# Overflow-block matmuls of the expert loop in quarter-width column tiles with a conditional second half, and the token scatter spread over both experts of a pair

A Trainium2 kernel in Tile, reviewed for correctness before it was run.

## The reference

~~~python
import math
import jax, jax.numpy as jnp
from jax import lax
import numpy as np
D_MODEL = 1024
BATCH = 1
SEQ = 256
DEPTH = 1
CONV_CH = 512
CONV_KERNEL = 31
ATTN_HEADS = 4
ATTN_HEAD_DIM = 64
ATTN_V_DIM = 2 * ATTN_HEAD_DIM
ATTN_WIDTH = ATTN_HEADS * ATTN_V_DIM
MIX_WIDTH = CONV_CH + ATTN_WIDTH
IN_COLS = 2 * CONV_CH + 3 * ATTN_WIDTH
N_EXPERTS = 32
TOP_K = 4
D_FF = D_MODEL
SWIGLU_LIMIT = 7.0
SWIGLU_ALPHA = 1.702
Q_BLOCK = 128
ROW_BLOCK = 256
N_MOD = 6
EPS = 1e-5
kernel_name = "hymba_conformer_diffattn_moe_adaln"
def rms_norm(x, g):
    xf = x.astype(jnp.float32)
    y = xf * lax.rsqrt(jnp.mean(xf * xf, axis=-1, keepdims=True) + EPS)
    return (y * g.astype(jnp.float32)).astype(x.dtype)
def layer_norm(x, g, b):
    xf = x.astype(jnp.float32)
    mu = jnp.mean(xf, axis=-1, keepdims=True)
    xc = xf - mu
    y = xc * lax.rsqrt(jnp.mean(xc * xc, axis=-1, keepdims=True) + EPS)
    return (y * g.astype(jnp.float32) + b.astype(jnp.float32)).astype(x.dtype)
def alibi_slopes(n_heads):
    return jnp.exp2(-8.0 * jnp.arange(1, n_heads + 1, dtype=jnp.float32) / n_heads)
def conformer_conv(u, conv_w, conv_b, ln_g, ln_b):
    a, g = jnp.split(u, 2, axis=-1)
    h = a * jax.nn.sigmoid(g)
    h = lax.conv_general_dilated(
        h, conv_w[:, None, :].astype(h.dtype), window_strides=(1,),
        padding=[(CONV_KERNEL // 2, CONV_KERNEL // 2)],
        dimension_numbers=("NWC", "WIO", "NWC"),
        feature_group_count=CONV_CH) + conv_b
    h = layer_norm(h, ln_g, ln_b)
    return jax.nn.silu(h)
def diff_attention(q, k, v, lam, subln_g, lam_init):
    B, S = q.shape[0], q.shape[1]
    n_blocks = S // Q_BLOCK
    scale = ATTN_HEAD_DIM ** -0.5
    slopes = alibi_slopes(ATTN_HEADS)[None, :, None, None, None]
    kpos = jnp.arange(S, dtype=jnp.float32)
    qb = q.reshape(B, n_blocks, Q_BLOCK, ATTN_HEADS, 2, ATTN_HEAD_DIM).transpose(1, 0, 2, 3, 4, 5)
    def block(args):
        q_blk, j = args
        s = jnp.einsum("bqhcd,bkhcd->bhcqk", q_blk, k).astype(jnp.float32) * scale
        qpos = (j * Q_BLOCK + jnp.arange(Q_BLOCK)).astype(jnp.float32)
        dist = jnp.abs(qpos[:, None] - kpos[None, :])
        p = jax.nn.softmax(s - slopes * dist, axis=-1)
        p = p[:, :, 0] - lam * p[:, :, 1]
        return jnp.einsum("bhqk,bkhe->bqhe", p.astype(v.dtype), v)
    o = lax.map(block, (qb, jnp.arange(n_blocks)))
    o = o.transpose(1, 0, 2, 3, 4).reshape(B, S, ATTN_HEADS, ATTN_V_DIM)
    o = rms_norm(o, subln_g) * (1.0 - lam_init)
    return o.reshape(B, S, ATTN_WIDTH)
def routed_experts(h, w_router, b_router, w_gate_up, b_gate_up, w_down, b_down):
    B, S, D = h.shape
    N = B * S
    t = h.reshape(N, D)
    logits = (t @ w_router + b_router).astype(jnp.float32)
    top_v, top_i = lax.top_k(logits, TOP_K)
    gates = jax.nn.softmax(top_v, axis=-1)
    A = N * TOP_K
    e_flat = top_i.reshape(A)
    order = jnp.argsort(e_flat)
    e_sorted = e_flat[order]
    tok_sorted = order // TOP_K
    gate_sorted = gates.reshape(A)[order]
    counts = jnp.bincount(e_flat, length=N_EXPERTS)
    padded = (counts + ROW_BLOCK - 1) // ROW_BLOCK * ROW_BLOCK
    start = jnp.cumsum(counts) - counts
    pend = jnp.cumsum(padded)
    pstart = pend - padded
    dest = pstart[e_sorted] + jnp.arange(A) - start[e_sorted]
    n_blocks = -(-A // ROW_BLOCK) + N_EXPERTS
    P = n_blocks * ROW_BLOCK
    buf_tok = jnp.zeros((P,), jnp.int32).at[dest].set(tok_sorted.astype(jnp.int32))
    buf_gate = jnp.zeros((P,), jnp.float32).at[dest].set(gate_sorted)
    blk_expert = jnp.minimum(
        jnp.searchsorted(pend, jnp.arange(n_blocks) * ROW_BLOCK, side="right"), N_EXPERTS - 1)
    def expert_block(args):
        tok, e = args
        xb = t[tok]
        gu = xb @ w_gate_up[e] + b_gate_up[e]
        g, u = jnp.split(gu, 2, axis=-1)
        g = jnp.minimum(g, SWIGLU_LIMIT)
        u = jnp.clip(u, -SWIGLU_LIMIT, SWIGLU_LIMIT)
        y = (u + 1.0) * (g * jax.nn.sigmoid(SWIGLU_ALPHA * g))
        return y @ w_down[e] + b_down[e]
    out = lax.map(expert_block, (buf_tok.reshape(n_blocks, ROW_BLOCK), blk_expert))
    out = out.reshape(P, D) * buf_gate[:, None].astype(out.dtype)
    y = jax.ops.segment_sum(out, buf_tok, num_segments=N)
    return y.reshape(B, S, D)
def setup_inputs(seed: int = 0) -> dict:
    key = jax.random.key(seed)
    ks = jax.random.split(key, 24)
    L, D, E = DEPTH, D_MODEL, N_EXPERTS
    n = lambda k, shape, s: jax.random.normal(k, shape, jnp.float32) * s
    return {
        "x": n(ks[0], (BATCH, SEQ, D), 1.0),
        "c": n(ks[1], (BATCH, D), 1.0),
        "w_ada": n(ks[2], (L, D, N_MOD * D), 0.5 * D ** -0.5),
        "b_ada": n(ks[3], (L, N_MOD * D), 0.02),
        "norm1_g": 1.0 + n(ks[4], (L, D), 0.02),
        "w_in": n(ks[5], (L, D, IN_COLS), D ** -0.5),
        "q_norm_g": 1.0 + n(ks[6], (L, ATTN_HEAD_DIM), 0.02),
        "k_norm_g": 1.0 + n(ks[7], (L, ATTN_HEAD_DIM), 0.02),
        "lambda_q1": n(ks[8], (L, ATTN_HEAD_DIM), 0.1),
        "lambda_k1": n(ks[9], (L, ATTN_HEAD_DIM), 0.1),
        "lambda_q2": n(ks[10], (L, ATTN_HEAD_DIM), 0.1),
        "lambda_k2": n(ks[11], (L, ATTN_HEAD_DIM), 0.1),
        "subln_g": 1.0 + n(ks[12], (L, ATTN_V_DIM), 0.02),
        "conv_w": n(ks[13], (L, CONV_KERNEL, CONV_CH), CONV_KERNEL ** -0.5),
        "conv_b": n(ks[14], (L, CONV_CH), 0.02),
        "conv_ln_g": 1.0 + n(ks[15], (L, CONV_CH), 0.02),
        "conv_ln_b": n(ks[16], (L, CONV_CH), 0.02),
        "w_out": n(ks[17], (L, MIX_WIDTH, D), MIX_WIDTH ** -0.5),
        "norm2_g": 1.0 + n(ks[18], (L, D), 0.02),
        "w_router": n(ks[19], (L, D, E), D ** -0.5),
        "b_router": n(ks[20], (L, E), 0.01),
        "w_gate_up": n(ks[21], (L, E, D, 2 * D_FF), D ** -0.5),
        "b_gate_up": n(ks[22], (L, E, 2 * D_FF), 0.02),
        "w_down": n(ks[23], (L, E, D_FF, D), D_FF ** -0.5),
        "b_down": n(jax.random.fold_in(key, 99), (L, E, D), 0.02),
    }
def reference(x, c, w_ada, b_ada, norm1_g, w_in, q_norm_g, k_norm_g, lambda_q1, lambda_k1,
              lambda_q2, lambda_k2, subln_g, conv_w, conv_b, conv_ln_g, conv_ln_b, w_out,
              norm2_g, w_router, b_router, w_gate_up, b_gate_up, w_down, b_down):
    B, S, D = x.shape
    for l in range(DEPTH):
        mod = jax.nn.silu(c) @ w_ada[l] + b_ada[l]
        shift1, scale1, gate1, shift2, scale2, gate2 = [m[:, None, :] for m in jnp.split(mod, N_MOD, axis=-1)]
        h = rms_norm(x, norm1_g[l]) * (1.0 + scale1) + shift1
        proj = h @ w_in[l]
        u_conv = proj[..., :2 * CONV_CH]
        q, k, v = jnp.split(proj[..., 2 * CONV_CH:], 3, axis=-1)
        q = rms_norm(q.reshape(B, S, ATTN_HEADS, 2, ATTN_HEAD_DIM), q_norm_g[l])
        k = rms_norm(k.reshape(B, S, ATTN_HEADS, 2, ATTN_HEAD_DIM), k_norm_g[l])
        v = v.reshape(B, S, ATTN_HEADS, ATTN_V_DIM)
        lam_init = 0.8 - 0.6 * math.exp(-0.3 * l)
        lam = (jnp.exp(jnp.sum(lambda_q1[l] * lambda_k1[l]).astype(jnp.float32))
               - jnp.exp(jnp.sum(lambda_q2[l] * lambda_k2[l]).astype(jnp.float32)) + lam_init)
        attn_out = diff_attention(q, k, v, lam, subln_g[l], lam_init)
        conv_out = conformer_conv(u_conv, conv_w[l], conv_b[l], conv_ln_g[l], conv_ln_b[l])
        mix = jnp.concatenate([conv_out, attn_out], axis=-1) @ w_out[l]
        x = x + gate1 * mix
        h2 = rms_norm(x, norm2_g[l]) * (1.0 + scale2) + shift2
        y = routed_experts(h2, w_router[l], b_router[l], w_gate_up[l], b_gate_up[l], w_down[l], b_down[l])
        x = x + gate2 * y
    return x
_drawn_inputs = setup_inputs
def setup_inputs(seed=0):
    import zlib
    import numpy as np
    out = dict(_drawn_inputs(seed))
    spreads = {}
    factors = {'norm1_g': 6.111,
     'q_norm_g': 8.0,
     'k_norm_g': 8.0,
     'lambda_q1': 3.524,
     'lambda_k1': 8.0,
     'lambda_q2': 8.0,
     'subln_g': 7.83,
     'conv_b': 8.0,
     'conv_ln_g': 8.0,
     'conv_ln_b': 8.0,
     'norm2_g': 3.878,
     'b_router': 4.593,
     'b_gate_up': 8.0,
     'b_down': 8.0}
    for name, (base, spread) in spreads.items():
        noise = np.random.default_rng([zlib.crc32(name.encode()), seed]).standard_normal(out[name].shape)
        drawn = base * np.exp(spread * noise) if base else spread * noise
        out[name] = __import__('jax').numpy.asarray(drawn.astype(out[name].dtype))
    for name, factor in factors.items():
        out[name] = (out[name] * factor).astype(out[name].dtype)
    return out
~~~

## The kernel before

This version passed the check below.

Parts that the change does not touch are left out, as marked.

~~~python
import concourse.bass as bass
import concourse.tile as tile
from concourse import mybir
F32 = mybir.dt.float32
BF = mybir.dt.bfloat16
I32 = mybir.dt.int32
AF = mybir.ActivationFunctionType
OP = mybir.AluOpType
AX = mybir.AxisListType
ET = mybir.EngineType
PSUM = bass.MemoryType.PSUM
T = 256
NT = 2
KD = 8
NE = 32
EPS = 1e-5
LAM0 = 0.2
SLOPES = [2.0 ** (-2 * (h + 1)) for h in range(4)]
PC = {}
_n = 0
for _name, _w in (("c", 8), ("n1", 8), ("n2", 8), ("bada", 48), ("cw", 124), ("cb", 4), ("lg", 4), ("lb", 4),
                  ("qg", 1), ("kg", 1), ("sg", 1), ("lam", 256), ("br", 32), ("wr", 256)):
    PC[_name] = (_n, _n + _w)
    _n += _w
NPAR = _n
def hybrid_layer(tc, xT_d, par_d, ada_d, win_d, wout_d, bgu_d, bdn_d, wgu_d, wdn_d, out_d):
    nc = tc.nc
    V, A, G, TE = nc.vector, nc.scalar, nc.gpsimd, nc.tensor
    opened = []
    def pool(**kw):
        p = tc.tile_pool(reuse_waits="tile", **kw)
# ... lines 32 to 42 left out
    par = mid.tile([128, NPAR], F32, name="par")
    nc.sync.dma_start(par, par_d)
    xT = cp.tile([128, KD, T], F32, name="xT")
# ... lines 46 to 52 left out
    def chunk(src, pl=ringA):
        t = pl.tile([128, 2048], F32, name="w")
        nc.sync.dma_start(t, src)
        return t
    ADA, WI, WO = {}, {}, {}
    def load_ada(s, q):
        ADA[s, q] = chunk(ada_d[s, q])
    pad = early.tile([128, 4, T + 31], F32, name="pad")
    acc = early.tile([128, 4, T], F32, name="acc")
    mean512 = early.tile([128, 128], F32, name="mean512")
    lp = early.tile([128, 2, 64], F32, name="lp")
    sq1 = early.tile([128, KD, T], F32, name="hT")
    qT = early.tile([128, 4, T], F32, name="qT")
    kT = early.tile([128, 4, T], F32, name="kT")
    alibi = early.tile([128, 4, NT, T], BF, name="alibi")
    bgu = early.tile([NE, 2048], F32, name="s8")
    vt = early.tile([128, NT, 512], F32, name="vt")
    b3m = early.tile([NE, 2048], BF, name="osb")
    dist = early.tile([128, NT, T], F32, name="sqq")
# ... lines 72 to 86 left out
    fold_w = [ringW.tile([128, 2048], F32, name="w") for i in range(2)]
# ... lines 88 to 91 left out
    dgrid = mid.tile([128, 128], I32, name="dgrid")
    G.iota(dgrid, pattern=[[1, 128]], base=0, channel_multiplier=-1)
    iota = cp.tile([128, T], F32, name="iota")
# ... lines 95 to 97 left out
    def rms_scale(ss, n, width, tag, between=lambda: None):
        m, r, t, u = [(cp if tag == "2" and i == 1 else mid).tile([128, width], I32 if i == 2 else F32, name=x + tag)
# ... lines 100 to 104 left out
        for i in range(3):
# ... lines 106 to 110 left out
            between()
        return r
    order = tc.manual_schedule(engines={ET.PE, ET.DVE, ET.Activation, ET.SP, ET.Pool})
    order.__enter__()
    zero = mid.tile([128, 512], BF, name="zero")
    V.memset(zero, 0.0)
    identf = cp.tile([128, 128], F32, name="identf")
# ... lines 118 to 121 left out
    fold = mid.tile([128, 32], F32, name="fold")
# ... lines 123 to 125 left out
    cwp = mid.tile([128, 4, 32], F32, name="cwp")
    V.memset(cwp[:, :, 31:], 0.0)
    quad = mid.tile([128, 1], F32, name="quad")
# ... lines 129 to 132 left out
    pcr = [ps_c.tile([128, 512], F32, name=f"cr{i}") for i in range(2)]
    for i in range(8):
        TE.matmul(pcr[i % 2], zero[:, 0:128], zero, start=True, stop=True)
    cs = mid.tile([128, KD], F32, name="cs")
# ... lines 137 to 139 left out
    crow = cp.tile([128, 1024], F32, name="crow")
    for h in range(2):
        for k in range(4):
            TE.transpose(pcr[h][:, k * 128:k * 128 + 128], cs[:, 4 * h + k:4 * h + k + 1].to_broadcast([128, 128]),
                         identf)
    for h in range(2):
        A.activation(crow[:, 512 * h:512 * h + 512], pcr[h], AF.Copy)
    modT = cp.tile([128, 6, KD], F32, name="modT")
    pcw = ps_c.tile([128, 4, 32], F32, name="ss")
# ... lines 149 to 152 left out
    cwr = mid.tile([128, 4, 4, 8], F32, name="cwr")
    A.activation(cwr.rearrange("p b j g -> p b (j g)"), pcw, AF.Copy)
    def make_folds(i):
        V.tensor_tensor(fold_w[i].rearrange("p (n b c) -> p n b c", b=4, c=32),
                        fold[:, None, None, :].to_broadcast([128, 16, 4, 32]),
                        cwr[:, :, 2 * i:2 * i + 2].rearrange("p b j g -> p (j g) b")[:, :, :, None]
                        .to_broadcast([128, 16, 4, 32]), OP.mult)
    make_folds(1)
    def mod(s, q, halves=(0, 1)):
# ... lines 162 to 165 left out
        if 1 not in halves:
            return
        m = modT[:, s, 2 * q:2 * q + 2]
        V.tensor_add(m, m, pc("bada", 8 * s + 2 * q, 8 * s + 2 * q + 2))
    for q in range(4):
        part = slice(2 * q, 2 * q + 2)
        A.activation(sq1[:, part], xT[:, part], AF.Square)
    ssr = ps_c.tile([128, T], F32, name="ss")
    for k in range(KD):
        g = k % 4 * 32
        TE.matmul(ssr[g:g + 32], mean512[:, 0:32], sq1[:, k], start=k < 4, stop=k > 3)
    ssrow = mid.tile([128, T], F32, name="ssrow")
    A.activation(ssrow, ssr, AF.Copy)
    ss1 = ps_c.tile([128, NT], F32, name="ss")
    for t in range(NT):
        TE.matmul(ss1[:, t:t + 1], ssrow[:, t * 128:t * 128 + 128], quad, start=True, stop=True)
    a1 = mid.tile([128, KD], F32, name="a1")
# ... lines 183 to 189 left out
    rb = ps_c.tile([128, T], F32, name="rb")
    for t in range(NT):
        TE.transpose(rb[:, t * 128:t * 128 + 128], r1[:, t:t + 1].to_broadcast([128, 128]), identf)
    hT = early.tile([128, KD, T], F32, name="hT")
    def norm_x(q):
        ks = slice(2 * q, 2 * q + 2)
        V.tensor_mul(hT[:, ks], xT[:, ks], rb[:, None, :].to_broadcast([128, 2, T]))
    def make_h(q):
        for k in range(2 * q, 2 * q + 2):
            if k % 2:
                A.activation(hT[:, k], hT[:, k], AF.Identity, scale=a1[:, k:k + 1], bias=modT[:, 0, k:k + 1])
            else:
                V.tensor_scalar(hT[:, k], hT[:, k], a1[:, k:k + 1], modT[:, 0, k:k + 1],
                                op0=OP.mult, op1=OP.add)
    pcv = [ps_c.tile([128, 2, T], F32, name=f"cv{j}") for j in range(4)]
    def conv_in(q, j):
        for g in range(2):
            for kk in range(2):
                k = 2 * q + kk
                o = kk * 1024 + g * 512 + j * 128
                TE.matmul(pcv[j][:, g], WI[0, q][:, o:o + 128], hT[:, k], start=k == 0 and g == 0,
                          stop=k == KD - 1, skip_group_check=True)
    JS = (2, 3, 1, 0)
    XS = {}
    def spread(j):
        XS[j] = early.tile([128, 4, T + 28], F32, name="xs", bufs=2)
        for b in range(4):
            px = ps_s.tile([128, T + 28], F32, name="pt", bufs=2)
            for i in range(4):
                TE.matmul(px[32 * i:32 * i + 32], identf[:, 32 * b:32 * b + 32],
                          pad[:, j, i:i + T + 28], start=True, stop=True)
            A.activation(XS[j][:, b], px, AF.Copy)
    def conv(j):
        pcn = ps_s.tile([128, T], F32, name="pc")
        for g in range(8):
            for b in range(4):
                o = (j % 2 * 8 + g) * 128 + b * 32
                TE.matmul(pcn[32 * b:32 * b + 32], fold_w[j // 2][:, o:o + 32], XS[j][:, b, 4 * g:4 * g + T],
                          start=g == 0, stop=g == 7)
        A.activation(acc[:, j], pcn, AF.Identity, bias=pc("cb", j))
    tiny = mid.tile([128, 1], F32, name="tiny")
    def table(f):
        A.activation(tiny, identf[:, 0:1], f)
    b3 = cp.tile([96, 2048], BF, name="b3")
    identb = mid.tile([128, 128], BF, name="identb")
    before = mid.tile([128, 128], BF, name="before")
    onesb = mid.tile([128, 128], BF, name="onesb")
    ehot = cp.tile([96, NE], BF, name="ehot")
    eh = early.tile([96, 3, NE], F32, name="eh")
    lam = mid.tile([128, 2], F32, name="lam")
    gq8 = mid.tile([128, 1], F32, name="gq8")
    sg8 = mid.tile([128, 1], F32, name="sg8")
    for q in range(4):
# ... lines 243 to 250 left out
        elif q == 1:
            for h in range(2):
                A.activation(alibi[:, h], dist, AF.Copy, scale=-SLOPES[h])
        elif q == 2:
            for h in range(2, 4):
                A.activation(alibi[:, h], dist, AF.Copy, scale=-SLOPES[h])
        else:
            table(AF.Sigmoid)
        for j in JS:
            conv_in(q, j)
            if q == 3:
                sg = early.tile([128, T], F32, name="qn", bufs=2)
# ... lines 263 to 268 left out
    mixT = mid.tile([128, KD, T], F32, name="mixT")
    pall = early.tile([128, 8, T], F32, name="s8")
    osb = early.tile([128, 8, 128], F32, name="osb")
    PQ, SQ = {}, {}
    def proj(w, t):
        PQ[w, t] = ps_s.tile([128, 512], F32, name="pq", bufs=4)
        for k in range(KD):
            TE.matmul(PQ[w, t], hT[:, k, t * 128:t * 128 + 128],
                      WI[1 + w, k // 4][:, (k % 4) * 512:(k % 4) * 512 + 512], start=k == 0, stop=k == KD - 1)
    def head_squares(w, t):
        if t == 0:
            SQ[w] = mid.tile([128, NT, 8], F32, name=f"sq{w}")
        sq = early.tile([128, 512], F32, name="sqq")
        A.activation(sq, PQ[w, t], AF.Square)
        V.tensor_reduce(SQ[w][:, t], sq.rearrange("p (g i) -> p g i", i=64), axis=AX.X, op=OP.add)
    def head_norm(w):
        r = rms_scale(SQ[w].rearrange("p a b -> p (a b)"), 64, 16, f"q{w}")
        for t in range(NT):
            qn = early.tile([128, 8, 64], F32, name="qn", bufs=2)
            V.tensor_mul(qn, PQ[w, t].rearrange("p (g i) -> p g i", i=64),
                         r[:, 8 * t:8 * t + 8, None].to_broadcast([128, 8, 64]))
            PQ[w, t] = qn
    def head_turn(w, t):
        qn = PQ[w, t]
        tp = ps_s.tile([128, 4, 128], F32, name="pt", bufs=2)
        for h in range(4):
            TE.transpose(tp[:, h], qn[:, 2 * h:2 * h + 2].rearrange("p a b -> p (a b)"), identf)
        ts = slice(t * 128, t * 128 + 128)
        A.activation((qT, kT)[w][:, :, ts], tp, AF.Copy, scale=(gq8, pc("kg"))[w])
    SC, SM = {}, {}
    def scores(h):
        SC[h] = sp = [ps_s.tile([128, NT, T], F32, name="pq", bufs=4) for c in range(2)]
        for t in range(NT):
            for c in range(2):
                cs_ = slice(64 * c, 64 * c + 64)
                TE.matmul(sp[c][:, t], qT[cs_, h, t * 128:t * 128 + 128], kT[cs_, h], start=t == 0, stop=False,
                          skip_group_check=True)
        for c in range(2):
            TE.matmul(sp[c], identb, alibi[:, h], start=False, stop=True, skip_group_check=True)
    def softmax(h):
        sp = SC.pop(h)
        nm = early.tile([128, 2, NT], F32, name="nm", bufs=2)
        for c in range(2):
            V.tensor_reduce(nm[:, c], sp[c], axis=AX.X, op=OP.max, negate=True)
        p1 = early.tile([128, NT, T], F32, name="p1", bufs=2)
        sm = early.tile([128, 2, NT], F32, name="smx", bufs=2)
        for c in range(2):
            for t in range(NT):
                A.activation(p1[:, t] if c else pall[:, 2 * h + t], sp[c][:, t], AF.Exp, bias=nm[:, c, t:t + 1],
                             accum_out=sm[:, c, t:t + 1])
        SM[h] = p1, sm
    def difference(h):
        p1, sm = SM.pop(h)
        V.reciprocal(sm, sm)
        V.tensor_mul(sm[:, 1], sm[:, 1], nlam.to_broadcast([128, NT]))
        for t in range(NT):
            p0 = pall[:, 2 * h + t]
            V.tensor_scalar(p0, p0, sm[:, 0, t:t + 1], None, op0=OP.mult)
            V.scalar_tensor_tensor(p0, p1[:, t], sm[:, 1, t:t + 1], p0, op0=OP.mult, op1=OP.add)
    PO = {}
    def turn_p(h):
        for u in (2 * h, 2 * h + 1):
            pt = ps_s.tile([128, NT, 128], F32, name="pt", bufs=2)
            for kt in range(NT):
                TE.transpose(pt[:, kt], pall[:, u, kt * 128:kt * 128 + 128], identf)
            A.activation(pall[:, u], pt.rearrange("p a b -> p (a b)"), AF.Copy)
    def attend(u):
        h = u // 2
        if u % 4 == 0:
            PO[u // 4] = ps_s.tile([128, 4, 128], F32, name="po")
# ... lines 339 to 341 left out
    def head_out(i, **kw):
        sq = early.tile([128, 4, 128], F32, name="sqq")
        A.activation(sq, PO[i], AF.Square)
        ss = mid.tile([128, 4], F32, name="sso", bufs=2)
        V.tensor_reduce(ss, sq, axis=AX.X, op=OP.add)
        ro = rms_scale(ss, 128, 4, f"o{i}", **kw)
        V.tensor_mul(osb[:, 4 * i:4 * i + 4], PO[i], ro[:, :, None].to_broadcast([128, 4, 128]))
    def head_mix(h):
        pt = ps_s.tile([128, NT, 128], F32, name="pt", bufs=2)
        for t in range(NT):
            TE.transpose(pt[:, t], osb[:, 2 * h + t], identf)
        A.activation(mixT[:, 4 + h], pt.rearrange("p a b -> p (a b)"), AF.Copy, scale=sg8)
    proj(0, 0)
    spread(2)
# ... lines 356 to 364 left out
    spread(3)
    A.activation(b3[0:32], bgu, AF.Copy)
    mod(4, 1)
    head_squares(0, 1)
# ... lines 369 to 371 left out
    spread(1)
    V.tensor_sub(bgu, bgu, b3[0:32])
    A.activation(b3m, bgu, AF.Copy)
    for t in range(NT):
        head_turn(0, t)
    mod(4, 2)
    head_squares(1, 0)
    V.tensor_sub(bgu, bgu, b3m)
    A.activation(b3[32:64], b3m, AF.Copy)
    A.activation(b3[64:96], bgu, AF.Copy)
    proj(1, 1)
    spread(0)
# ... lines 384 to 390 left out
    nlam = mid.tile([128, 1], F32, name="nlam")
# ... lines 392 to 396 left out
    scores(0)
    A.activation(vt[:, 0], PQ[2, 0], AF.Copy)
    mod(3, 0)
    proj(2, 1)
    softmax(0)
    A.activation(vt[:, 1], PQ[2, 1], AF.Copy)
    scores(1)
    mod(3, 1, (0,))
# ... lines 405 to 415 left out
    mu = ps_s.tile([128, T], F32, name="pc")
# ... lines 417 to 422 left out
    scores(3)
    V.tensor_sub(acc, acc, mu[:, None, :].to_broadcast([128, 4, T]))
    sqc = early.tile([128, 4, T + 31], F32, name="pad")
    A.activation(sqc[:, :, :T], acc, AF.Square)
    difference(2)
    softmax(3)
    vsr = ps_s.tile([128, T], F32, name="pc")
    for j in range(4):
        TE.matmul(vsr[32 * j:32 * j + 32], mean512[:, 0:32], sqc[:, j, :T], start=True, stop=True)
    vrow = mid.tile([128, T], F32, name="ssrow")
    A.activation(vrow, vsr, AF.Copy)
    vs = ps_s.tile([128, 2], F32, name="pc")
    for t in range(NT):
# ... lines 436 to 438 left out
    rbc = ps_s.tile([128, T], F32, name="pc")
    for t in range(NT):
        TE.transpose(rbc[:, t * 128:t * 128 + 128], rv[:, t:t + 1].to_broadcast([128, 128]), identf)
    difference(3)
    table(AF.Sigmoid)
    for j in range(4):
        V.tensor_mul(acc[:, j], acc[:, j], rbc)
        A.activation(sqc[:, j, :T], acc[:, j], AF.Sigmoid, scale=pc("lg", j), bias=pc("lb", j))
        V.tensor_scalar(acc[:, j], acc[:, j], pc("lg", j), pc("lb", j), op0=OP.mult, op1=OP.add)
    for j in range(4):
# ... lines 449 to 453 left out
    po4 = [ps_s.tile([128, 2, T], F32, name="pq", bufs=4) for i in range(4)]
    def out_proj(d, i, ks, first=False, last=False):
        for k in ks:
            o = (k % 2) * 1024 + d * 128
            TE.matmul(po4[d // 2][:, d % 2], WO[i][k // 2][:, o:o + 128], mixT[:, 4 * i + k],
                      start=first and k == 0 and d % 2 == 0, stop=last and k == 3, skip_group_check=True)
    a2 = cp.tile([128, KD], F32, name="a2")
    for d in range(2):
# ... lines 462 to 469 left out
    wr = mid.tile([128, KD, NE], F32, name="wr")
    V.tensor_mul(wr, pc("wr").rearrange("p (k e) -> p k e", e=NE), a2[:, :, None].to_broadcast([128, KD, NE]))
    mod(3, 3)
    for h in (2, 3):
# ... lines 474 to 477 left out
    rbias = mid.tile([128, NE], F32, name="rbias")
    sb = ps_s.tile([128, NE], F32, name="pc")
    for k in range(KD):
        TE.matmul(sb, sh2[:, k:k + 1].to_broadcast([128, 128]), pc("wr", 32 * k, 32 * k + 32),
                  start=k == 0, stop=k == KD - 1)
    mod(2, 0)
    mod(2, 1)
# ... lines 485 to 487 left out
    V.tensor_add(eh[:, 0], eh[:, 0], eh[:, 1])
    V.tensor_add(ehot, eh[:, 0], eh[:, 2])
    close(early)
    ringB = pool(name="ringB", bufs=7, side="right")
# ... lines 492 to 494 left out
    def wtile():
        pl = pattern[(counter[0]) % len(pattern)]
        counter[0] += 1
        return pl.tile([128, 2048], F32, name="w")
    def wchunk(src):
        t = wtile()
        nc.sync.dma_start(t, src)
        return t
    x2 = xT
    xtok = cp.tile([128, NT, 1024], F32, name="xtok")
    ss2 = ps_s.tile([128, 2], F32, name="po")
    pl = ps_s.tile([128, NT, NE], F32, name="pc")
    S2 = {}
    s2all = late.tile([128, T], F32, name="s2all")
    ones1 = late.tile([128, 1], F32, name="ones1")
    G.memset(ones1, 1.0)
    def residual(d):
        V.scalar_tensor_tensor(x2[:, d], po4[d // 2][:, d % 2], modT[:, 2, d:d + 1], xT[:, d],
                               op0=OP.mult, op1=OP.add)
        if d:
            S2[d] = late.tile([128, T], F32, name="s2", bufs=2)
        A.activation(S2[d] if d else s2all, x2[:, d], AF.Square)
    def add_squares(d):
        V.tensor_add(s2all, s2all, S2[d])
    def route(d):
        for t in range(NT):
            ts = slice(t * 128, t * 128 + 128)
            TE.matmul(pl[:, t], x2[:, d, ts], wr[:, d], start=d == 0 and t == 0, stop=d == KD - 1,
                      skip_group_check=True)
    def squares(s2, first):
        for t in range(NT):
            TE.matmul(ss2[:, t:t + 1], s2[:, t * 128:t * 128 + 128], ones1, start=first and t == 0, stop=not first,
                      skip_group_check=True)
    def turn_x(t, q):
        px = ps_s.tile([128, 4, 128], F32, name="pt", bufs=2)
        for i in range(4):
            TE.transpose(px[:, i], x2[:, 4 * q + i, t * 128:t * 128 + 128], identf)
        A.activation(xtok[:, t, q * 512:q * 512 + 512], px.rearrange("p a b -> p (a b)"), AF.Copy)
    MODS = {0: (2, 2), 1: (2, 3), 3: (5, 0), 4: (5, 1), 6: (5, 2), 5: (5, 3)}
    before_d = None
    for d in (0, 1, 2, 3, 4, 6, 5, 7):
        out_proj(d, 1, range(4), last=True)
        residual(d)
        if d in MODS:
            mod(*MODS[d])
        if before_d is not None:
            route(before_d)
            if before_d:
# ... lines 543 to 546 left out
    squares(s2all, True)
    route(KD - 1)
    squares(S2[7], False)
    for t in range(NT):
        turn_x(t, 1)
    warm = ps_s.tile([128, 512], F32, name="pt", bufs=2)
# ... lines 553 to 555 left out
    L = cp.tile([128, NT, NE], F32, name="L")
    m8 = cp.tile([128, NT, 8], F32, name="m8")
    mk = cp.tile([128, NT, NE], F32, name="mk")
    eq = mid.tile([128, NT, NE], F32, name="eq")
    need = mid.tile([128, NT], F32, name="need")
    cum = mid.tile([128, NT, NE], F32, name="cum")
    ge = cp.tile([128, NT, NE], F32, name="ge")
    nmx = cp.tile([128, NT], F32, name="nmx")
    gs = cp.tile([128, NT], F32, name="gs")
    mkb = mid.tile([128, NT, NE], BF, name="mkb")
    for t in range(NT):
        V.scalar_tensor_tensor(L[:, t], pl[:, t], r2[:, t:t + 1], rbias, op0=OP.mult, op1=OP.add)
    for t in range(NT):
        V.max(m8[:, t], L[:, t])
    fourth = m8[:, :, 3:4].to_broadcast([128, NT, NE])
    V.tensor_tensor(eq, L, fourth, OP.is_equal)
    V.tensor_tensor(mk, L, fourth, OP.is_gt)
# ... lines 573 to 579 left out
    pp = ps_s.tile([128, 3, NE], F32, name="pt", bufs=2)
    TE.matmul(pp[:, 0], before, mkb[:, 0], start=True, stop=True)
    TE.matmul(pp[:, 1], onesb, mkb[:, 0], start=True, stop=False)
    TE.matmul(pp[:, 1], before, mkb[:, 1], start=False, stop=True)
    TE.matmul(pp[:, 2], onesb, mkb[:, 0], start=True, stop=False)
    TE.matmul(pp[:, 2], onesb, mkb[:, 1], start=False, stop=True)
    warm = ps_s.tile([128, 512], F32, name="pt", bufs=2)
    for i in range(6):
        TE.matmul(warm, zero[:, 0:128], zero, start=True, stop=True)
    V.tensor_add(mk, mk, eq)
    pos = cp.tile([128, NT, NE], F32, name="pos")
    V.scalar_tensor_tensor(pos, pp[:, 0:2], 1.0, mk, op0=OP.add, op1=OP.mult)
    counts = cp.tile([1, NE + 2], F32, name="counts")
    V.tensor_copy(counts[:, :NE], pp[0:1, 2])
    cnt = cp.tile([1, NE + 2], I32, name="cnt")
    XG, S, O, PP = {}, {}, {}, {}
    def affine(dst, src, k):
        if k % 2:
            A.activation(dst, src, AF.Identity, scale=a2[:, k:k + 1], bias=sh2[:, k:k + 1])
        else:
            V.tensor_scalar(dst, src, a2[:, k:k + 1], sh2[:, k:k + 1], op0=OP.mult, op1=OP.add)
    def hots(es, name, weight):
        hot = wk.tile([128, NT, 2, 64], F32, name=name)
        for t in range(NT):
            for i, e in enumerate(es):
                V.tensor_scalar(hot[:, t, i], iota[:, 0:64], pos[:, t, e:e + 1], weight(t, e),
                                op0=OP.is_equal, op1=OP.mult)
        return hot.rearrange("p a b c -> p a (b c)")
    def gate_hots(es):
        return hots(es, "hotg", lambda t, e: ge[:, t, e:e + 1])
    def prep_hot(p):
        PP[p] = hots((2 * p, 2 * p + 1), "hot", lambda t, e: r2[:, t:t + 1])
        XG[p] = wk.tile([128, KD, 128], F32, name="xg", bufs=2)
    def gather(p, q, tag="misc"):
        px = ps_e.tile([128, 4, 128], F32, name=tag)
        for i in range(4):
            k = 4 * q + i
            for t in range(NT):
                TE.matmul(px[:, i], xtok[:, t, k * 128:k * 128 + 128], PP[p][:, t], start=t == 0, stop=t == NT - 1)
        return px
    def gathered(p, q, px):
        for i in range(4):
            affine(XG[p][:, 4 * q + i], px[:, i], 4 * q + i)
    def prep_s(p, hot, tag="pg"):
        px = ps_e.tile([128, NT, 128], F32, name=tag)
        for t in range(NT):
            TE.transpose(px[:, t], hot[:, t], identf)
        S[p] = wk.tile([128, NT, 128], F32, name="s", bufs=2)
        A.activation(S[p], px, AF.Copy)
    def scatter(p):
        for d in range(KD):
            TE.matmul(Y[d // 2][:, d % 2], O[p][:, d * 128:d * 128 + 128], S[p].rearrange("p a b -> p (a b)"),
                      start=False, stop=False, skip_group_check=True)
    def scatter_one(d):
        TE.matmul(Y[d // 2][:, d % 2], O[NE // 2 - 1][0:64, d * 128:d * 128 + 128],
                  S[NE // 2 - 1].rearrange("p a b -> p (a b)")[0:64], start=False, stop=False, skip_group_check=True)
    def bias(e, g, tag=None):
        P = ps_e.tile([128, 512], F32, name=tag or ("pg", "pu")[g])
        for n in range(2):
            o = g * 1024 + n * 512
            TE.matmul(P[64 * n:64 * n + 64], ehot[:, e:e + 1].to_broadcast([96, 64]), b3[:, o:o + 512],
                      start=True, stop=False)
        return P
    def gate_up(P, xg, W, between=None):
        for k in range(KD):
            if between:
                between(k)
            for n in range(2):
                o = (k % 2) * 1024 + n * 512
                TE.matmul(P[64 * n:64 * n + 64], xg[:, k], W[k // 2][:, o:o + 512], start=False, stop=k == KD - 1)
        return P
    def act_g(P, sg=None):
        gp = wk.tile([128, 512], F32, name="gp")
        V.tensor_scalar(gp, P, 7.0, None, op0=OP.min)
        if sg is None:
            sg = wk.tile([128, 512], F32, name="sg")
        A.activation(sg, gp, AF.Sigmoid, scale=1.702)
        V.tensor_mul(sg, gp, sg)
        return sg
    def act_u(P, sg, out=None):
        y = wk.tile([128, 512], F32, name="gp")
        V.tensor_scalar(y, P, -7.0, 7.0, op0=OP.max, op1=OP.min)
        out = y if out is None else out
        V.scalar_tensor_tensor(out, y, 1.0, sg, op0=OP.add, op1=OP.mult)
        return out
    def turn(y, yT=None):
        px = ps_e.tile([128, 4, 128], F32, name="pu")
        for j in range(4):
            TE.transpose(px[:, j], y[:, j * 128:j * 128 + 128], identf)
        if yT is None:
            yT = wk.tile([128, 4, 128], F32, name="yT")
        A.activation(yT[:, 0:2], px[:, 0:2], AF.Copy)
        V.tensor_copy(yT[:, 2:4], px[:, 2:4])
        return yT
    def down_part(W, f, n):
        if W is LAST:
            return W[2 * n + f // 4][:, (f % 4) * 512:(f % 4) * 512 + 512]
        o = (f % 2) * 1024 + n * 512
        return W[f // 2][:, o:o + 512]
    def down(yT, W):
        P = ps_e.tile([128, 512], F32, name="pd")
        for f in range(8):
            for n in range(2):
                half, j = divmod(f, 4)
                TE.matmul(P[64 * n:64 * n + 64], yT[:, j, half * 64:half * 64 + 64], down_part(W, f, n),
                          start=f == 0, stop=f == 7)
        return P
    def extra_hot(e, b):
        hot = wk.tile([128, NT, 64], F32, name="hx")
        for t in range(NT):
            V.tensor_scalar(hot[:, t], iota[:, 64 * b:64 * b + 64], pos[:, t, e:e + 1], r2[:, t:t + 1],
                            op0=OP.is_equal, op1=OP.mult)
        return hot
    def extra_gate(e, b, W, hot):
        xg = more2.rearrange("p (k s) -> p k s", k=KD)
        for q, tag in enumerate(("misc", "pd")):
            px = ps_e.tile([128, 4, 64], F32, name=tag)
            for i in range(4):
                k = 4 * q + i
                for t in range(NT):
                    TE.matmul(px[:, i], xtok[:, t, k * 128:k * 128 + 128], hot[:, t], start=t == 0, stop=t == NT - 1)
            for i in range(4):
                affine(xg[:, 4 * q + i], px[:, i], 4 * q + i)
        hg = more1.rearrange("p (t c s) -> p t c s", t=NT, c=2)
        for t in range(NT):
            V.tensor_scalar(hg[:, t], iota[:, None, 64 * b:64 * b + 64].to_broadcast([128, 2, 64]),
                            pos[:, t, e:e + 1], ge[:, t, e:e + 1], op0=OP.is_equal, op1=OP.mult)
        act_g(gate_up(bias(e, 0), xg, W), more3)
        px = ps_e.tile([128, NT, 128], F32, name="misc")
        for t in range(NT):
            TE.transpose(px[:, t], more1[:, t * 128:t * 128 + 128], identf)
        A.activation(more1.rearrange("p (a b) -> p a b", a=NT), px, AF.Copy)
    def extra_up(e, W):
        xg = more2.rearrange("p (k s) -> p k s", k=KD)
        act_u(gate_up(bias(e, 1, "pg"), xg, W), more3, more3)
    def extra_down(W):
        P = down(turn(more3, more2.rearrange("p (a b) -> p a b", a=4)), W)
        V.tensor_copy(more2[0:64], P[0:64])
        A.activation(more2[64:128], P[64:128], AF.Copy)
        for d in range(KD):
            hs = slice(d // 4 * 64, d // 4 * 64 + 64)
            TE.matmul(Y[d // 2][:, d % 2], more2[hs, (d % 4) * 128:(d % 4) * 128 + 128], more1[hs],
                      start=False, stop=False, skip_group_check=True)
    def extra(e, b, W, D):
        extra_gate(e, b, W[0:4], extra_hot(e, b))
        extra_up(e, W[4:8])
        extra_down(D)
    def count(i, engines=(ET.PE, ET.Activation, ET.DVE)):
        return nc.values_load(cnt[0:1, i:i + 1], engines=engines, min_val=0, max_val=2 * T,
                              skip_runtime_bounds_check_because="a count of tokens")
    LAST = []
    def expert_weights(e, again=False):
        gu = [wchunk(wgu_d[e, c // 4, c % 4]) for c in range(8)]
        if e < NE - 1 or again:
            return gu, [wchunk(wdn_d[e, c]) for c in range(4)]
        for n in range(2):
            for g in range(2):
                t = wtile()
                for c in range(2):
                    nc.sync.dma_start(t.rearrange("p (f d) -> p f d", d=512)[:, 2 * c:2 * c + 2],
                                      wdn_d[e, 2 * g + c].rearrange("p (f d) -> p f d", d=1024)[:, :, 512 * n:512 * n + 512])
                LAST.append(t)
        return gu, LAST
    close(late)
    close(ps_s)
    close(mid)
    wk = pool(name="work", bufs=1, side="left")
    ps_y = pool(name="ps_y", bufs=1, space=PSUM, side="left")
    ps_e = pool(name="ps_e", bufs=1, space=PSUM, side="right")
    more1 = wk.tile([128, 256], F32, name="more1")
    more2 = wk.tile([128, 512], F32, name="more2")
    more3 = wk.tile([128, 512], F32, name="more3")
    Y = [ps_y.tile([128, 2, T], F32, name=f"y{i}") for i in range(4)]
    prep_hot(0)
    first = [gather(0, 0), gather(0, 1, "pd")]
    for q in range(2):
        gathered(0, q, first[q])
    PG = bias(0, 0)
# ... lines 758 to 761 left out
    for t in range(NT):
        A.activation(ge[:, t], L[:, t], AF.Exp, bias=nmx[:, t:t + 1])
    V.tensor_mul(ge, ge, mk)
    V.tensor_reduce(gs, ge, axis=AX.X, op=OP.add)
    V.reciprocal(gs, gs)
    V.tensor_mul(ge, ge, gs[:, :, None].to_broadcast([128, NT, NE]))
    bdn = wk.tile([NE, 1024], F32, name="o")
    nc.gpsimd.dma_start(bdn, bdn_d)
    gT = wk.tile([NE, T], F32, name="s", bufs=2)
    def turn_gates(k):
        if k == 6:
            pgt = ps_e.tile([128, T], F32, name="pu")
            for t in range(NT):
                TE.transpose(pgt[0:32, t * 128:t * 128 + 128], ge[:, t], identf)
            V.tensor_copy(gT, pgt[0:32])
    for e in range(NE):
        p, i = divmod(e, 2)
        W, D = expert_weights(e)
        xg = XG[p][:, :, 64 * i:64 * i + 64]
        hx = extra_hot(e, 1)
        sg = act_g(gate_up(PG, xg, W[0:4], None if e else turn_gates))
        n = count(e)
        with tc.If(n > 64):
            extra_gate(e, 1, W[0:4], hx)
        if i == 0 and p + 1 < NE // 2:
            prep_hot(p + 1)
        last = e == NE - 1
        if e == NE - 2:
            hotg = gate_hots((e, e + 1))
            hotd = hots((e + 1, e + 1), "hot", lambda t, e: ge[:, t, e:e + 1])
        elif i == 1 and not last:
            hotg = gate_hots((e - 1, e))
        y = act_u(gate_up(bias(e, 1), xg, W[4:8], scatter_one if last else None), sg)
        if last:
            prep_s(p + 1, hotd, "misc")
        if e == NE - 2 or i == 1 and not last:
            prep_s(p, hotg)
        if p + 1 < NE // 2:
            px = gather(p + 1, i)
        yT = turn(y)
        if p + 1 < NE // 2:
            gathered(p + 1, i, px)
        with tc.If(n > 64):
            extra_up(e, W[4:8])
        if i == 0 and p:
            scatter(p - 1)
        if e == 0:
            for d in range(KD):
                TE.matmul(Y[d // 2][:, d % 2], bdn[:, d * 128:d * 128 + 128], gT, start=d % 2 == 0, stop=False,
                          skip_group_check=True)
        if last:
            break
        PG = bias(e + 1, 0)
        P = down(yT, D)
        if i == 0:
            O[p] = wk.tile([128, 1024], F32, name="o")
        for h in range(2):
            dst = O[p][64 * i:64 * i + 64, 512 * h:512 * h + 512]
            if h == 0:
                V.tensor_copy(dst, P[0:64])
            else:
                A.activation(dst, P[64:128], AF.Copy)
        with tc.If(n > 64):
            extra_down(D)
    def add_out(d):
        V.scalar_tensor_tensor(x2[:, d], Y[d // 2][:, d % 2], modT[:, 5, d:d + 1], x2[:, d],
                               op0=OP.mult, op1=OP.add)
        if d % 2:
            nc.sync.dma_start(out_d[:, d - 1:d + 1], x2[:, d - 1:d + 1])
    ends = []
    for h in range(2):
        P = ps_e.tile([128, 512], F32, name=("pd", "pg")[h])
        for f in range(8):
            half, j = divmod(f, 4)
            o = f % 2 * 64
            TE.matmul(P[o:o + 64], yT[:, j, half * 64:half * 64 + 64], down_part(D, f, h), start=f < 2, stop=f > 5)
        o = wk.tile([128, 512], F32, name=("gp", "sg")[h])
        V.tensor_copy(o[:, 0:256], P[:, 0:256])
        A.activation(o[:, 256:512], P[:, 256:512], AF.Copy)
        ends.append(o)
    for d in range(KD):
        j = d % 4
        TE.matmul(Y[d // 2][:, d % 2], ends[d // 4][:, j * 128:j * 128 + 128], S[p + 1].rearrange("p a b -> p (a b)"),
                  start=False, stop=d % 2 == 1, skip_group_check=True)
        if d % 2:
            add_out(d - 1)
            add_out(d)
    every = (ET.PE, ET.Activation, ET.DVE, ET.SP)
    nil = wk.tile([128, 256], F32, name="hot").bitcast(BF)
    V.memset(nil, 0.0)
    late_n = count(NE + 1, every)
    with tc.If(late_n > 128):
        for j in range(4):
            TE.matmul(Y[j].rearrange("p a b -> p (a b)"), nil[:, 0:128], nil, start=True, stop=False,
                      skip_group_check=True)
    with tc.If(n > 64):
        extra_down(D)
    most_n = count(NE, every)
    with tc.If(most_n > 128):
        for e in range(NE):
            n = count(e, every)
            with tc.If(n > 128):
                W, D = expert_weights(e, True)
                extra(e, 2, W, D)
                with tc.If(n > 192):
                    extra(e, 3, W, D)
    with tc.If(late_n > 128):
        for d in range(KD):
            add_out(d)
    order.__exit__(None, None, None)
    for r, p in reversed(opened):
        p.__exit__(None, None, None)
def kernel(**inputs):
    import numpy as np
    import concourse.bacc as bacc
    from concourse.bass_utils import run_bass_kernel_spmd
    a = {k: np.asarray(v) for k, v in inputs.items()}
    def cols(v):
        return v.reshape(-1, 128).T
    def rows(v):
        return np.broadcast_to(v.reshape(1, -1), (128, v.size))
    par = np.concatenate([
        cols(a["c"][0]), cols(a["norm1_g"][0]), cols(a["norm2_g"][0]), cols(a["b_ada"][0]),
# ... lines 885 to 907 left out
    arrays = {f"in_{k}_dram": np.ascontiguousarray(v) for k, v in arrays.items()}
    nc = bacc.Bacc("TRN2", target_bir_lowering=False, num_devices=1)
    args = [nc.dram_tensor(k, v.shape, mybir.dt.from_np(v.dtype), kind="ExternalInput").ap()
            for k, v in arrays.items()]
    args.append(nc.dram_tensor("out_0_dram", (128, 8, 256), F32, kind="ExternalOutput").ap())
    with tile.TileContext(nc) as tc:
        hybrid_layer(tc, *args)
    r = run_bass_kernel_spmd(nc, [arrays], core_ids=[0])
    got = np.asarray(r.results[0]["out_0_dram"])
    return np.ascontiguousarray(got.transpose(2, 1, 0)).reshape(1, 256, 1024)
~~~

## The change

An expert with more than 64 tokens runs an extra block of 64 slots, often nearly empty. The change lays that block out as two 32-slot halves, each spread over four 32-column tiles of the PE array, and runs the second half only when the token count reaches it. It also spreads the eight scatter matmuls of the previous expert pair over the two iterations of the current pair, four output chunks each, so that the PE load is more even.

~~~diff
--- before.py
+++ after.py
@@ -625,10 +625,10 @@
         for t in range(NT):
             TE.transpose(px[:, t], hot[:, t], identf)
         S[p] = wk.tile([128, NT, 128], F32, name="s", bufs=2)
         A.activation(S[p], px, AF.Copy)
-    def scatter(p):
-        for d in range(KD):
+    def scatter(p, ds):
+        for d in ds:
             TE.matmul(Y[d // 2][:, d % 2], O[p][:, d * 128:d * 128 + 128], S[p].rearrange("p a b -> p (a b)"),
                       start=False, stop=False, skip_group_check=True)
     def scatter_one(d):
         TE.matmul(Y[d // 2][:, d % 2], O[NE // 2 - 1][0:64, d * 128:d * 128 + 128],
@@ -683,15 +683,50 @@
                 half, j = divmod(f, 4)
                 TE.matmul(P[64 * n:64 * n + 64], yT[:, j, half * 64:half * 64 + 64], down_part(W, f, n),
                           start=f == 0, stop=f == 7)
         return P
+    def bias_q(e, g):
+        P = ps_e.tile([128, 2, 256], F32, name=("pg", "misc")[g])
+        for q in range(4):
+            o = g * 1024 + q * 256
+            TE.matmul(P[32 * q:32 * q + 32], ehot[:, e:e + 1].to_broadcast([96, 32]),
+                      b3[:, None, o:o + 256].to_broadcast([96, 2, 256]), start=True, stop=False,
+                      skip_group_check=True)
+        return P
+    def gate_up_q(P, xg, W, more):
+        def part(b):
+            for k in range(KD):
+                for q in range(4):
+                    o = (k % 2) * 1024 + q * 256
+                    TE.matmul(P[32 * q:32 * q + 32, b], xg[:, k, 32 * b:32 * b + 32], W[k // 2][:, o:o + 256],
+                              start=False, stop=k == KD - 1, skip_group_check=True)
+        part(0)
+        with tc.If(more):
+            part(1)
+        return P.rearrange("p b c -> p (b c)")
+    def down_q(yT, W, more):
+        P = ps_e.tile([128, 2, 256], F32, name="pd")
+        V.memset(P, 0.0)
+        def part(b):
+            for f in range(8):
+                for q in range(4):
+                    if W is LAST:
+                        w = W[2 * (q // 2) + f // 4][:, (f % 4) * 512 + q % 2 * 256:(f % 4) * 512 + q % 2 * 256 + 256]
+                    else:
+                        w = W[f // 2][:, (f % 2) * 1024 + q * 256:(f % 2) * 1024 + q * 256 + 256]
+                    TE.matmul(P[32 * q:32 * q + 32, b], yT[:, 2 * b + f % 2, f // 2 * 32:f // 2 * 32 + 32], w,
+                              start=False, stop=f == 7, skip_group_check=True)
+        part(0)
+        with tc.If(more):
+            part(1)
+        return P
     def extra_hot(e, b):
         hot = wk.tile([128, NT, 64], F32, name="hx")
         for t in range(NT):
             V.tensor_scalar(hot[:, t], iota[:, 64 * b:64 * b + 64], pos[:, t, e:e + 1], r2[:, t:t + 1],
                             op0=OP.is_equal, op1=OP.mult)
         return hot
-    def extra_gate(e, b, W, hot):
+    def extra_gate(e, b, W, hot, n):
         xg = more2.rearrange("p (k s) -> p k s", k=KD)
         for q, tag in enumerate(("misc", "pd")):
             px = ps_e.tile([128, 4, 64], F32, name=tag)
             for i in range(4):
@@ -703,28 +738,34 @@
         hg = more1.rearrange("p (t c s) -> p t c s", t=NT, c=2)
         for t in range(NT):
             V.tensor_scalar(hg[:, t], iota[:, None, 64 * b:64 * b + 64].to_broadcast([128, 2, 64]),
                             pos[:, t, e:e + 1], ge[:, t, e:e + 1], op0=OP.is_equal, op1=OP.mult)
-        act_g(gate_up(bias(e, 0), xg, W), more3)
+        act_g(gate_up_q(bias_q(e, 0), xg, W, n > 64 * b + 32), more3)
         px = ps_e.tile([128, NT, 128], F32, name="misc")
         for t in range(NT):
             TE.transpose(px[:, t], more1[:, t * 128:t * 128 + 128], identf)
         A.activation(more1.rearrange("p (a b) -> p a b", a=NT), px, AF.Copy)
-    def extra_up(e, W):
+    def extra_up(e, b, W, n):
         xg = more2.rearrange("p (k s) -> p k s", k=KD)
-        act_u(gate_up(bias(e, 1, "pg"), xg, W), more3, more3)
-    def extra_down(W):
-        P = down(turn(more3, more2.rearrange("p (a b) -> p a b", a=4)), W)
-        V.tensor_copy(more2[0:64], P[0:64])
-        A.activation(more2[64:128], P[64:128], AF.Copy)
+        act_u(gate_up_q(bias_q(e, 1), xg, W, n > 64 * b + 32), more3, more3)
+    def extra_down(b, W, n):
+        P = down_q(turn(more3, more2.rearrange("p (a b) -> p a b", a=4)), W, n > 64 * b + 32)
+        for i in range(2):
+            for q in range(4):
+                o = q // 2 * 64 + 32 * i
+                dst = more2[o:o + 32, q % 2 * 256:q % 2 * 256 + 256]
+                if q % 2:
+                    A.activation(dst, P[32 * q:32 * q + 32, i], AF.Copy)
+                else:
+                    V.tensor_copy(dst, P[32 * q:32 * q + 32, i])
         for d in range(KD):
             hs = slice(d // 4 * 64, d // 4 * 64 + 64)
             TE.matmul(Y[d // 2][:, d % 2], more2[hs, (d % 4) * 128:(d % 4) * 128 + 128], more1[hs],
                       start=False, stop=False, skip_group_check=True)
-    def extra(e, b, W, D):
-        extra_gate(e, b, W[0:4], extra_hot(e, b))
-        extra_up(e, W[4:8])
-        extra_down(D)
+    def extra(e, b, W, D, n):
+        extra_gate(e, b, W[0:4], extra_hot(e, b), n)
+        extra_up(e, b, W[4:8], n)
+        extra_down(b, D, n)
     def count(i, engines=(ET.PE, ET.Activation, ET.DVE)):
         return nc.values_load(cnt[0:1, i:i + 1], engines=engines, min_val=0, max_val=2 * T,
                               skip_runtime_bounds_check_because="a count of tokens")
     LAST = []
@@ -781,9 +822,9 @@
         hx = extra_hot(e, 1)
         sg = act_g(gate_up(PG, xg, W[0:4], None if e else turn_gates))
         n = count(e)
         with tc.If(n > 64):
-            extra_gate(e, 1, W[0:4], hx)
+            extra_gate(e, 1, W[0:4], hx, n)
         if i == 0 and p + 1 < NE // 2:
             prep_hot(p + 1)
         last = e == NE - 1
         if e == NE - 2:
@@ -801,11 +842,11 @@
         yT = turn(y)
         if p + 1 < NE // 2:
             gathered(p + 1, i, px)
         with tc.If(n > 64):
-            extra_up(e, W[4:8])
-        if i == 0 and p:
-            scatter(p - 1)
+            extra_up(e, 1, W[4:8], n)
+        if p:
+            scatter(p - 1, range(4 * i, 4 * i + 4))
         if e == 0:
             for d in range(KD):
                 TE.matmul(Y[d // 2][:, d % 2], bdn[:, d * 128:d * 128 + 128], gT, start=d % 2 == 0, stop=False,
                           skip_group_check=True)
@@ -821,9 +862,9 @@
                 V.tensor_copy(dst, P[0:64])
             else:
                 A.activation(dst, P[64:128], AF.Copy)
         with tc.If(n > 64):
-            extra_down(D)
+            extra_down(1, D, n)
     def add_out(d):
         V.scalar_tensor_tensor(x2[:, d], Y[d // 2][:, d % 2], modT[:, 5, d:d + 1], x2[:, d],
                                op0=OP.mult, op1=OP.add)
         if d % 2:
@@ -854,18 +895,18 @@
         for j in range(4):
             TE.matmul(Y[j].rearrange("p a b -> p (a b)"), nil[:, 0:128], nil, start=True, stop=False,
                       skip_group_check=True)
     with tc.If(n > 64):
-        extra_down(D)
+        extra_down(1, D, n)
     most_n = count(NE, every)
     with tc.If(most_n > 128):
         for e in range(NE):
             n = count(e, every)
             with tc.If(n > 128):
                 W, D = expert_weights(e, True)
-                extra(e, 2, W, D)
+                extra(e, 2, W, D, n)
                 with tc.If(n > 192):
-                    extra(e, 3, W, D)
+                    extra(e, 3, W, D, n)
     with tc.If(late_n > 128):
         for d in range(KD):
             add_out(d)
     order.__exit__(None, None, None)
~~~

## The check

The check is the build for the chip, then a run in the instruction-level simulator with its race detector on. The run must end, and the outputs must be finite and agree with the reference within bounds. The ways it can end:

A. it passes
B. a data race: two accesses to the same memory (SBUF, PSUM or DRAM) that nothing orders, a PSUM bank conflict among them
C. a semaphore race: a wait that different increments can meet, or an increment or clear that is not ordered with a wait and can change what the wait sees
D. deadlock or hang: instructions wait on each other for ever, whether the build finds the cycle, the simulator stops, or the run times out
E. NaN or inf turns up in an output or on the way
F. wrong values: finite, but they differ from the reference by more than the check allows
G. a read of memory that was never written or still holds another tile's data, or an access out of bounds
H. the build refuses the kernel: no space, an operand or instruction that the hardware rules do not allow, or a check of the builder such as low-precision accumulation
I. the chip stops the program with an error

## The review, before the run

**Scatter and the `o` slot (highest risk).** `wk` is `pool(name="work", bufs=1, side="left")`. `O[p] = wk.tile([128, 1024], F32, name="o")` passes no `bufs`, unlike `s` and `xg`, so tag `o` has one slot.

Before the change, all eight readers of `O[p - 1]` were issued at e = 2p. They came ahead of the first write of `O[p]` in that same iteration, so the slot was free.

Now `scatter(p - 1, range(4 * i, 4 * i + 4))` leaves d = 4..7 to e = 2p + 1. Trace the first case:
- e = 0 and e = 1 fill `O[0]`.
- e = 2 (p = 1, i = 0) issues `scatter(0, 0..3)`, then creates `O[1]`. The first write is `V.tensor_copy(dst, P[0:64])`, which needs the slot of `O[0]`.
- `O[0]` is released only after its last accessor, which is `scatter(0, 4..7)` on PE at e = 3.
- In PE order that scatter follows `yT = turn(y)` of e = 3. Its transposes need `y` from `act_u` of e = 3 on DVE.
- `order = tc.manual_schedule(...)` includes `ET.DVE` and `ET.PE`, so the code order stands. DVE cannot reach `act_u` of e = 3 before the copy of e = 2.

The cycle is: DVE copy into `O[1]`, then PE scatter of `O[0]`, then PE turn, then DVE `act_u`, then back to the DVE copy. It does not depend on token counts. No line gives `o` a second slot.

**`s` slots.** There are two. In the steady state `S[p]` takes the slot of `S[p-2]`, whose last scatter was at e = 2p - 1, so this is safe. At e = 31, however, `prep_s(p + 1, hotd, "misc")` claims the slot of `S[14]`, while `scatter(14, 4..7)` comes later in that iteration. ACT then waits on that scatter. If the extra block runs, `bias_q(e, 1)` also waits for `misc`, which ACT has not read. This is a second hazard of the same kind.

**PSUM tags.** `bias_q` for the up half moves from `pg` to `misc`. `gathered` has already read the gather's `misc` tile by then, so this is safe before the last expert. The tiles are 2 × 256 fp32, exactly one bank.

**Accumulation flags.** In `bias_q` each of the four `start=True` matmuls clears only its own quadrant and writes all 512 columns. In `down_q`, `V.memset(P, 0.0)` precedes matmuls with `start=False`. The Trainium skill's PSUM page says that on trn2 a zero seed gives the same result whether the written-bit is set or clear. The skipped half reads as zero.

**Layouts.**
- After `act_u`, row 32q+s and column 256b+c hold slot 32b+s, feature 256q+c. After the transpose, j = 2b + f%2 and the column block is f//2, which matches `yT[:, 2 * b + f % 2, f // 2 * 32:...]`.
- The `LAST` indexing selects output half q//2 and row group f//4, as `down_part` does.
- `more2[o:o + 32, ...]` with o = 64(q//2) + 32i restores the previous scatter layout. All partition starts are multiples of 32.

**Conditionals.** `n > 64 * b + 32` guards PE work only, and `n` is loaded on PE. Nested `tc.If` was already used. Skipped gate/up columns hold finite bias values, and their slots have zero scatter weight.

**Numerics, races, bounds.** The same sums are taken in fp32. No new out-of-range slice turned up. Tile orders the conflicting cross-engine accesses to the tiles here.

**Least trusted place.** `scatter(p - 1, range(4 * i, 4 * i + 4))` against the single-slot `O[p]`. Tile should find at build that the slot can never be freed. A stale read is the remote alternative, should the slot be handed over anyway.

Chances: A 5%, B 1%, C 1%, D 84%, E 1%, F 2%, G 3%, H 3%, I 0%.

Forecast: D.

## The result

The version deadlocked.

~~~text
DeadlockException: Deadlock detected!
Tile o_2531 (needed by I-2532, InstTensorCopy from kernel.py::862) is waiting for a slot of tag 'o' (without tag= or offset=, a tile's tag is its name) of pool 'work' (bufs=1); all of that tag's slots are held by o_1730.
Tile w_3035 (needed by I-3036, InstDMACopy from kernel.py::501) is waiting for a slot of tag 'w' (without tag= or offset=, a tile's tag is its name) of pool 'ringB' (bufs=7); all of that tag's slots are held by w_2240, w_2242, w_2645, w_2647, w_3029, w_3031, w_3033.
If the tiles on a line above must be live at the same time, raise bufs= for their tag or give some of them another tag.
  line 954, in kernel: with tile.TileContext(nc) as tc:
~~~

## The repair

A later version passed the same check. Against the failing version:

~~~diff
--- before.py
+++ after.py
@@ -131,19 +131,19 @@
         V.memset(quad[32 * i:32 * i + 1], 1.0)
     ps_c = pool(name="ps_c", bufs=1, space=PSUM, side="right")
     pcr = [ps_c.tile([128, 512], F32, name=f"cr{i}") for i in range(2)]
     for i in range(8):
         TE.matmul(pcr[i % 2], zero[:, 0:128], zero, start=True, stop=True)
     cs = mid.tile([128, KD], F32, name="cs")
     A.activation(cs, pc("c"), AF.Sigmoid)
     V.tensor_mul(cs, cs, pc("c"))
     V.tensor_copy(cwp[:, :, 0:31], pc("cw").rearrange("p (j i) -> p j i", i=31))
-    crow = cp.tile([128, 1024], F32, name="crow")
+    crow = mid.tile([128, 1024], F32, name="crow")
     for h in range(2):
         for k in range(4):
             TE.transpose(pcr[h][:, k * 128:k * 128 + 128], cs[:, 4 * h + k:4 * h + k + 1].to_broadcast([128, 128]),
                          identf)
     for h in range(2):
         A.activation(crow[:, 512 * h:512 * h + 512], pcr[h], AF.Copy)
     modT = cp.tile([128, 6, KD], F32, name="modT")
     pcw = ps_c.tile([128, 4, 32], F32, name="ss")
     cwq = cwp.rearrange("p j (g s) -> p (j g) s", s=4)
@@ -304,19 +304,19 @@
                 TE.matmul(sp[c][:, t], qT[cs_, h, t * 128:t * 128 + 128], kT[cs_, h], start=t == 0, stop=False,
                           skip_group_check=True)
         for c in range(2):
             TE.matmul(sp[c], identb, alibi[:, h], start=False, stop=True, skip_group_check=True)
     def softmax(h):
         sp = SC.pop(h)
         nm = early.tile([128, 2, NT], F32, name="nm", bufs=2)
         for c in range(2):
             V.tensor_reduce(nm[:, c], sp[c], axis=AX.X, op=OP.max, negate=True)
-        p1 = early.tile([128, NT, T], F32, name="p1", bufs=2)
+        p1 = early.tile([128, NT, T], F32, name="qn", bufs=2)
         sm = early.tile([128, 2, NT], F32, name="smx", bufs=2)
         for c in range(2):
             for t in range(NT):
                 A.activation(p1[:, t] if c else pall[:, 2 * h + t], sp[c][:, t], AF.Exp, bias=nm[:, c, t:t + 1],
                              accum_out=sm[:, c, t:t + 1])
         SM[h] = p1, sm
     def difference(h):
         p1, sm = SM.pop(h)
         V.reciprocal(sm, sm)
@@ -800,19 +800,19 @@
     V.tensor_scalar(counts[:, NE + 1:], counts[:, NE - 1:NE], 64.0, counts[:, NE:NE + 1], op0=OP.add, op1=OP.max)
     V.tensor_copy(cnt, counts)
     V.tensor_scalar(nmx, m8[:, :, 0], -1.0, None, op0=OP.mult)
     for t in range(NT):
         A.activation(ge[:, t], L[:, t], AF.Exp, bias=nmx[:, t:t + 1])
     V.tensor_mul(ge, ge, mk)
     V.tensor_reduce(gs, ge, axis=AX.X, op=OP.add)
     V.reciprocal(gs, gs)
     V.tensor_mul(ge, ge, gs[:, :, None].to_broadcast([128, NT, NE]))
-    bdn = wk.tile([NE, 1024], F32, name="o")
+    bdn = wk.tile([NE, 1024], F32, name="o", bufs=2)
     nc.gpsimd.dma_start(bdn, bdn_d)
     gT = wk.tile([NE, T], F32, name="s", bufs=2)
     def turn_gates(k):
         if k == 6:
             pgt = ps_e.tile([128, T], F32, name="pu")
             for t in range(NT):
                 TE.transpose(pgt[0:32, t * 128:t * 128 + 128], ge[:, t], identf)
             V.tensor_copy(gT, pgt[0:32])
     for e in range(NE):
@@ -849,19 +849,19 @@
         if e == 0:
             for d in range(KD):
                 TE.matmul(Y[d // 2][:, d % 2], bdn[:, d * 128:d * 128 + 128], gT, start=d % 2 == 0, stop=False,
                           skip_group_check=True)
         if last:
             break
         PG = bias(e + 1, 0)
         P = down(yT, D)
         if i == 0:
-            O[p] = wk.tile([128, 1024], F32, name="o")
+            O[p] = wk.tile([128, 1024], F32, name="o", bufs=2)
         for h in range(2):
             dst = O[p][64 * i:64 * i + 64, 512 * h:512 * h + 512]
             if h == 0:
                 V.tensor_copy(dst, P[0:64])
             else:
                 A.activation(dst, P[64:128], AF.Copy)
         with tc.If(n > 64):
             extra_down(1, D, n)
     def add_out(d):
~~~

## Which parts matter

Each of these was run through the same check:

- the repair without its part at lines 313 to 313 (from `p1 = early.tile([128, NT, T], F32, name="p1", bufs=2)`) of the failing version: passed the check
- only the part of the repair at lines 809 to 809 (from `bdn = wk.tile([NE, 1024], F32, name="o")`) of the failing version: was refused by the build ("AssertionError: In a pool, same tags must have the same bufs, align_bytes and offset, but bufs 1 != 2 or align_bytes 32 != 32 or offset None != None for o /   line 955, in kernel: hybrid_layer(tc, *args) /   line 858, in hybrid_layer: O[p] = wk.tile([128, 1024], F32, name="o")")
- only the part of the repair at lines 858 to 858 (from `O[p] = wk.tile([128, 1024], F32, name="o")`) of the failing version: was refused by the build ("AssertionError: In a pool, same tags must have the same bufs, align_bytes and offset, but bufs 2 != 1 or align_bytes 32 != 32 or offset None != None for o /   line 955, in kernel: hybrid_layer(tc, *args) /   line 858, in hybrid_layer: O[p] = wk.tile([128, 1024], F32, name="o", bufs=2)")
- the repair without its part at lines 140 to 140 (from `crow = cp.tile([128, 1024], F32, name="crow")`) of the failing version: was refused by the build ("ValueError: Not enough space for pool "work" with 31.5 kb per partition, max_allocated=0 in MemoryType.SB. There was 28.59375 kb per partition left /   Pool allocated at kernel.py:32 /   line 955, in kernel: hybrid_layer(tc, *args)")
- the repair without its part at lines 809 to 809 (from `bdn = wk.tile([NE, 1024], F32, name="o")`) of the failing version: was refused by the build ("AssertionError: In a pool, same tags must have the same bufs, align_bytes and offset, but bufs 2 != 1 or align_bytes 32 != 32 or offset None != None for o /   line 955, in kernel: hybrid_layer(tc, *args) /   line 858, in hybrid_layer: O[p] = wk.tile([128, 1024], F32, name="o", bufs=2)")
- the repair without its part at lines 858 to 858 (from `O[p] = wk.tile([128, 1024], F32, name="o")`) of the failing version: was refused by the build ("AssertionError: In a pool, same tags must have the same bufs, align_bytes and offset, but bufs 1 != 2 or align_bytes 32 != 32 or offset None != None for o /   line 955, in kernel: hybrid_layer(tc, *args) /   line 858, in hybrid_layer: O[p] = wk.tile([128, 1024], F32, name="o")")

## Why

The fault is a lifetime that grew past its slot. `O[p] = wk.tile([128, 1024], F32, name="o")` takes its slot from `wk`, which is opened with `bufs=1`, so tag `o` has one slot. The change splits the readers of `O[p - 1]` with `scatter(p - 1, range(4 * i, 4 * i + 4))`. Chunks 0 to 3 are read at e = 2p, and chunks 4 to 7 only at e = 2p + 1.

In code order for p = 1:
- `O[0]` is filled at e = 0 and e = 1.
- At e = 2, `scatter(0, 0..3)` reads it.
- Still at e = 2, `V.tensor_copy(dst, P[0:64])` makes the first write of `O[1]`. This is the waiter.
- At e = 3, `scatter(0, 4..7)` makes the last read of `O[0]`. This is what the holder still owes.

So the waiter comes first, and the read that would free the slot lies one expert later. That read cannot move ahead. At e = 3 it stands on PE after `turn(y)`, whose transposes need `y` from `act_u` on DVE. That work follows the blocked copy in DVE order under `manual_schedule`. The `tc.If(n > 64)` block with `extra_down` also stands between the two, and Tile does not mix instructions inside such a block with those outside. Token counts play no part.

The message agrees. The part runs name the `O[p]` line as 858, and four lines on, 862, is that tensor copy. The holder should be an `O` tile and not `bdn`, because all reads of `bdn` stand before the first write of `O[0]`. The numbers 1730 and 2531 are not tied to trips here.

The `w` line names a weight load: line 501 is the DMA in `wchunk`. This is a consequence of the stall, since the repair leaves the weight rings alone and passes.

The version before had no such overlap. All eight scatter matmuls ran at e = 2p, ahead of the first write of `O[p]`.

The cure is `bufs=2` on tag `o`. `O[p]` then reuses the slot of `O[p - 2]`, last read at e = 2p - 1, before the write at e = 2p. For `O[1]`, `bdn` was last read at e = 0, so one of the two slots is free. The lifetimes fit two slots, so this is a real cure and not a silenced check.

Lines 809 and 858 must change together. With either alone the build refuses, because tiles of one tag must have the same `bufs`.

The `crow` line does not touch the cycle; it pays for the space. A second `o` slot costs 1024 × 4 bytes, or 4 KiB per partition. Without the move, `work` needs 31.5 kb and 28.59375 kb is left, a lack of 2.90625 kb. `mid` is closed before `wk` opens, so moving the 4 KiB `crow` there frees enough.

Renaming `p1` to `qn` is not needed: the repair without it passed.

The evidence does not settle how far each engine was scheduled when the build gave up. It also does not show whether the quarter-tile arithmetic was right in the failing version as such. The passing version keeps that code unchanged, which speaks for it.

## On a chip

The build finds the cycle, so no program reaches a chip. By the code, a program with that engine order and a wait for the slot would hang, which is the unsatisfiable set of waits that the Trainium skill's "Debugging Trainium Hangs" gives as a cause of kernel hangs; with the slot handed over unwaited, rows 0 to 63 of what `scatter` reads in chunks 4 to 7 would belong to the wrong pair, since rows 64 to 127 are rewritten only after that scatter. Neither was run.

## The review in hindsight

The review was right in letter and cause. The deciding step was to notice that `O[p]` "passes no `bufs`, unlike `s` and `xg`", and then to place the last read of `O[0]` at e = 3 against the first write of `O[1]` at e = 2. It also closed the cycle through `turn(y)` and `act_u` instead of stopping at a lifetime overlap.

One flaw is real. The paragraph on the `s` slots calls the e = 31 case "a second hazard of the same kind". The passing version leaves tag `s` at two slots and keeps `prep_s(p + 1, hotd, "misc")`, `bias_q` and the split scatter as they were, and the tool message names no `s` tile. So that place is no deadlock once `o` has two slots. The code shows why: the last reads of `S[15]` are the `scatter_one` matmuls inside the second `gate_up` of e = 31, ahead of `prep_s(p + 1, hotd, "misc")`. So `S[16]` can take the slot of `S[15]` while `S[14]` stays live; the review named the wrong slot.

The review also left out the `tc.If` blocks between waiter and freeing read; the cycle it drew closes without them.

## What to carry to other kernels

When a change moves some reads of a tile to a later loop trip, recount for each tag how many tiles are live at once, and compare the last read of the old tile with the first write of the next one in code order. If the first write comes earlier and, through engine order or data, the last read can run only after it, one slot deadlocks at build. Adding a slot has to be done on every tile of that tag, and its bytes must fit the pool; a long-lived buffer in another pool may have to move to make room.
